# A change to a kernel

A Trainium2 kernel in raw Bass for eight cores. Each change is traced through the code before it is run; then its result is given, and at the end why.

## The reference

~~~python
import math
import jax, jax.numpy as jnp
from jax import lax
import numpy as np
D_MODEL = 2048
BATCH = 4
SEQ = 4096
DEPTH = 1
N_DIFF_HEADS = 6
HEAD_DIM = 128
V_HEAD_DIM = 2 * HEAD_DIM
ATTN_QK_WIDTH = N_DIFF_HEADS * 2 * HEAD_DIM
ATTN_V_WIDTH = N_DIFF_HEADS * V_HEAD_DIM
LAYER_INDEX = 1
LAMBDA_INIT = 0.8 - 0.6 * math.exp(-0.3 * (LAYER_INDEX - 1))
Q_BLOCK = 128
ROPE_THETA = 500000.0
ROT_DIM = HEAD_DIM // 4
N_FOURIER_GROUPS = 4
FOURIER_GROUP_DIM = 128
FOURIER_WIDTH = N_FOURIER_GROUPS * FOURIER_GROUP_DIM
Q_END = ATTN_QK_WIDTH
K_END = Q_END + ATTN_QK_WIDTH
V_END = K_END + ATTN_V_WIDTH
F_END = V_END + FOURIER_WIDTH
GA_END = F_END + D_MODEL
GF_END = GA_END + D_MODEL
IN_WIDTH = GF_END
D_FF = ((8 * D_MODEL // 3 + 255) // 256) * 256
RMS_EPS = 1e-5
kernel_name = "gated_diffattn_fnet_hybrid_block"
def rmsnorm(x, g):
    xf = x.astype(jnp.float32)
    y = xf * lax.rsqrt(jnp.mean(xf * xf, axis=-1, keepdims=True) + RMS_EPS)
    return (y * g.astype(jnp.float32)).astype(x.dtype)
def rope_tables(seq_len, dtype):
    pos = jnp.arange(seq_len, dtype=jnp.float32)
    inv_freq = ROPE_THETA ** (-jnp.arange(0, ROT_DIM, 2, dtype=jnp.float32) / ROT_DIM)
    ang = pos[:, None] * inv_freq[None, :]
    cos = jnp.cos(ang)[None, :, None, None, :].astype(dtype)
    sin = jnp.sin(ang)[None, :, None, None, :].astype(dtype)
    return cos, sin
def partial_rope(x, cos, sin):
    xr, xp = x[..., :ROT_DIM], x[..., ROT_DIM:]
    x1, x2 = xr[..., : ROT_DIM // 2], xr[..., ROT_DIM // 2:]
    rot = jnp.concatenate([x1 * cos - x2 * sin, x2 * cos + x1 * sin], axis=-1)
    return jnp.concatenate([rot, xp], axis=-1)
def diff_attention(q, k, v, lam):
    b, s = q.shape[0], q.shape[1]
    n_blk = s // Q_BLOCK
    scale = 1.0 / math.sqrt(HEAD_DIM)
    qb = jnp.moveaxis(q.reshape(b, n_blk, Q_BLOCK, N_DIFF_HEADS, 2, HEAD_DIM), 1, 0)
    def one_block(qblk):
        sc = jnp.einsum('bqhcd,bkhcd->bhcqk', qblk, k).astype(jnp.float32) * scale
        p = jax.nn.softmax(sc, axis=-1)
        a = (p[:, :, 0] - lam * p[:, :, 1]).astype(v.dtype)
        return jnp.einsum('bhqk,bkhe->bqhe', a, v)
    o = lax.map(one_block, qb)
    return jnp.moveaxis(o, 0, 1).reshape(b, s, N_DIFF_HEADS, V_HEAD_DIM)
def fourier_mix(f):
    ff = jnp.fft.fft2(f.astype(jnp.float32), axes=(1, 3), norm="ortho")
    return jnp.real(ff).astype(f.dtype)
def setup_inputs(seed: int = 0) -> dict:
    key = jax.random.key(seed)
    ks = jax.random.split(key, 16)
    f32 = jnp.float32
    def dense(k, fan_in, fan_out):
        return jax.random.normal(k, (fan_in, fan_out), f32) * fan_in ** -0.5
    return {
        "x": jax.random.normal(ks[0], (BATCH, SEQ, D_MODEL), f32),
        "g_mix": 1.0 + 0.02 * jax.random.normal(ks[1], (D_MODEL,), f32),
        "w_in": dense(ks[2], D_MODEL, IN_WIDTH),
        "lambda_q1": 0.1 * jax.random.normal(ks[3], (HEAD_DIM,), f32),
        "lambda_k1": 0.1 * jax.random.normal(ks[4], (HEAD_DIM,), f32),
        "lambda_q2": 0.1 * jax.random.normal(ks[5], (HEAD_DIM,), f32),
        "lambda_k2": 0.1 * jax.random.normal(ks[6], (HEAD_DIM,), f32),
        "g_subln": 1.0 + 0.02 * jax.random.normal(ks[7], (V_HEAD_DIM,), f32),
        "w_attn_branch": dense(ks[8], ATTN_V_WIDTH, D_MODEL),
        "w_four_branch": dense(ks[9], FOURIER_WIDTH, D_MODEL),
        "w_out": dense(ks[10], D_MODEL, D_MODEL),
        "g_ffn": 1.0 + 0.02 * jax.random.normal(ks[11], (D_MODEL,), f32),
        "w_gate": dense(ks[12], D_MODEL, D_FF),
        "w_up": dense(ks[13], D_MODEL, D_FF),
        "w_down": dense(ks[14], D_FF, D_MODEL),
        "g_final": 1.0 + 0.02 * jax.random.normal(ks[15], (D_MODEL,), f32),
    }
def reference(x, g_mix, w_in, lambda_q1, lambda_k1, lambda_q2, lambda_k2, g_subln,
              w_attn_branch, w_four_branch, w_out, g_ffn, w_gate, w_up, w_down, g_final):
    b, s, _ = x.shape
    cos, sin = rope_tables(s, x.dtype)
    lam = (jnp.exp(jnp.sum(lambda_q1.astype(jnp.float32) * lambda_k1.astype(jnp.float32)))
           - jnp.exp(jnp.sum(lambda_q2.astype(jnp.float32) * lambda_k2.astype(jnp.float32)))
           + LAMBDA_INIT)
    for _ in range(DEPTH):
        h = rmsnorm(x, g_mix)
        z = h @ w_in
        q = z[..., :Q_END].reshape(b, s, N_DIFF_HEADS, 2, HEAD_DIM)
        k = z[..., Q_END:K_END].reshape(b, s, N_DIFF_HEADS, 2, HEAD_DIM)
        v = z[..., K_END:V_END].reshape(b, s, N_DIFF_HEADS, V_HEAD_DIM)
        f = z[..., V_END:F_END].reshape(b, s, N_FOURIER_GROUPS, FOURIER_GROUP_DIM)
        gate_a = jax.nn.sigmoid(z[..., F_END:GA_END])
        gate_f = jax.nn.sigmoid(z[..., GA_END:GF_END])
        q = partial_rope(q, cos, sin)
        k = partial_rope(k, cos, sin)
        o = diff_attention(q, k, v, lam)
        o = rmsnorm(o, g_subln) * (1.0 - LAMBDA_INIT)
        branch_a = o.reshape(b, s, ATTN_V_WIDTH) @ w_attn_branch
        fm = fourier_mix(f).reshape(b, s, FOURIER_WIDTH)
        branch_f = fm @ w_four_branch
        merged = gate_a * branch_a + gate_f * branch_f
        x = x + merged @ w_out
        h2 = rmsnorm(x, g_ffn)
        x = x + (jax.nn.silu(h2 @ w_gate) * (h2 @ w_up)) @ w_down
    return rmsnorm(x, g_final)
~~~

## The kernel

This version passes the check below. Parts that the changes do not touch are left out, as marked.

~~~python
import contextlib
import math
import numpy as np
import ml_dtypes
import concourse.bass as bass
import concourse.mybir as mybir
from concourse.bass_utils import run_bass_kernel_spmd
F32 = mybir.dt.float32
BF16 = mybir.dt.bfloat16
AF = mybir.ActivationFunctionType
ALU = mybir.AluOpType
AX = mybir.AxisListType
D = 2048
S_FULL = 4096
T_OWN = 2048
NH = 6
# ... lines 17 to 35 left out
        key = ('dma', op.sem) if op.is_dma else op.eng
# ... lines 37 to 41 left out
class Sched:
# ... lines 43 to 65 left out
    def _add_wait(self, op, d, kind, force=False):
        w = self.waited[op.eng]
        if d.is_dma:
            key = ('dma', d.sem)
# ... lines 70 to 73 left out
            op.waits.append((key, val, None))
        else:
# ... lines 76 to 83 left out
            op.waits.append((key, None, d))
    def _deps(self, op, reads, writes):
# ... lines 86 to 102 left out
        for d, kind in deps:
            if d is op or (kind == 'waw' and op.is_dma and d.is_dma and op.sem == d.sem):
# ... lines 105 to 114 left out
    def op(self, eng, fn, reads=(), writes=()):
        o = self._new(eng, fn, False, None)
        self._deps(o, reads, writes)
        return o
    def dma(self, eng, fn, reads=(), writes=(), sem=None):
        self.dma_cnt[sem] = self.dma_cnt.get(sem, 0) + 1
        o = self._new(eng, fn, True, sem)
        o.dval = self.dma_cnt[sem]
        self._deps(o, reads, writes)
        return o
# ... lines 125 to 140 left out
    def emit(self):
# ... lines 142 to 148 left out
        with contextlib.ExitStack() as st:
# ... lines 150 to 167 left out
            def _(eng):
                run('pe', eng)
            @block.scalar
            def _(eng):
                run('act', eng)
            @block.vector
            def _(eng):
                run('dve', eng)
            @block.gpsimd
            def _(eng):
                run('pool', eng)
            @block.sync
            def _(eng):
                run('sp', eng)
def build_nc(dbg=False, stop_after=None):
    nc = bass.Bass("TRN2", target_bir_lowering=False)
    S = Sched(nc)
    def din(name, shape):
        return nc.dram_tensor(name, shape, F32, kind="ExternalInput").ap()
    def dscr(name, shape, dt):
        kind = "ExternalOutput" if (dbg and name in dbg) else "Internal"
        return nc.dram_tensor(name, shape, dt, kind=kind).ap()
    xT = din("xT", [16, 128, S_FULL])
    w_z = din("w_z", [68, 128, 16, 128])
# ... lines 192 to 197 left out
    sgn = din("sgn", [128, 1])
# ... lines 199 to 202 left out
    rope_c = din("rope_c", [128, S_FULL])
    rope_s = din("rope_s", [128, S_FULL])
    dft_c = nc.dram_tensor("dft_c", [T_OWN, 1024], BF16, kind="ExternalInput").ap()
    dft_s = nc.dram_tensor("dft_s", [T_OWN, 1024], BF16, kind="ExternalInput").ap()
    dft_cd = din("dft_cd", [128, 4, 128])
    out = nc.dram_tensor("out", [16, 128, T_OWN], F32, kind="ExternalOutput").ap()
    q_scr = dscr("q_scr", [12, 128, T_OWN], BF16)
# ... lines 210 to 215 stand in the diff
    yT_scr = dscr("yT_scr", [4, 128, 4, 512], BF16)
    x2_scr = dscr("x2_scr", [16, 4, 128, 512], F32)
    x3_scr = dscr("x3_scr", [16, 2, 128, 512], F32)
# ... lines 219 to 225 stand in the diff
        S.op('pe', lambda e: e.transpose(out=o, in_=i, identity=idn), reads, writes)
    def act(o, i, func, reads, writes, scale=1.0, bias=None, accum=None):
        kw = {}
        if bias is not None:
            kw['bias'] = bias
        if accum is not None:
            kw['accum_out'] = accum
        S.op('act', lambda e: e.activation(out=o, in_=i, func=func, scale=scale, **kw), reads, writes)
    def tt(eng, o, a, b, op, reads, writes):
        S.op(eng, lambda e: e.tensor_tensor(out=o, in0=a, in1=b, op=op), reads, writes)
    def ts(eng, o, a, s1, s2, op0, op1, reads, writes):
        if s2 is None:
            S.op(eng, lambda e: e.tensor_scalar(out=o, in0=a, scalar1=s1, scalar2=None, op0=op0), reads, writes)
        else:
            S.op(eng, lambda e: e.tensor_scalar(out=o, in0=a, scalar1=s1, scalar2=s2, op0=op0, op1=op1), reads, writes)
    def stt(eng, o, a, s, b, op0, op1, reads, writes):
        S.op(eng, lambda e: e.scalar_tensor_tensor(out=o, in0=a, scalar=s, in1=b, op0=op0, op1=op1), reads, writes)
    def cp(eng, o, i, reads, writes):
        if eng == 'act':
            S.op('act', lambda e: e.copy(out=o, in_=i), reads, writes)
        else:
            S.op(eng, lambda e: e.tensor_copy(out=o, in_=i), reads, writes)
    def recip(o, i, reads, writes):
        S.op('dve', lambda e: e.reciprocal(out=o, in_=i), reads, writes)
    def dma(q, o, i, reads, writes, sem):
        S.dma(q, lambda e: e.dma_start(out=o, in_=i), reads, writes, sem)
    def bcast_rows(ap_row, n):
        return bass.AP(ap_row.tensor, ap_row.offset, [[0, 128], [1, n]])
    def load_kblock(q, tile3, src3, k_tot, t0, tn, reads, writes, sem, ksplit=4):
        for k0 in range(0, k_tot, ksplit):
            k1 = min(k_tot, k0 + ksplit)
            dma(q, tile3[:, k0:k1, :], src3[k0:k1, :, t0:t0 + tn].rearrange("k p t -> p k t"), reads, writes, sem)
    def store_kblock(q, dst3, tile3, k_tot, t0, tn, reads, writes, sem, ksplit=4):
        for k0 in range(0, k_tot, ksplit):
            k1 = min(k_tot, k0 + ksplit)
            dma(q, dst3[k0:k1, :, t0:t0 + tn].rearrange("k p t -> p k t"), tile3[:, k0:k1, :], reads, writes, sem)
    def load_blk(q, tile3, scr4, blk, k_tot, reads, writes, sem, ksplit=8):
        for k0 in range(0, k_tot, ksplit):
            k1 = min(k_tot, k0 + ksplit)
            dma(q, tile3[:, k0:k1, :], scr4[blk, :, k0:k1, :], reads, writes, sem)
    def store_blk(q, scr4, tile3, blk, k_tot, reads, writes, sem, ksplit=8):
        for k0 in range(0, k_tot, ksplit):
            k1 = min(k_tot, k0 + ksplit)
            dma(q, scr4[blk, :, k0:k1, :], tile3[:, k0:k1, :], reads, writes, sem)
    def load_w(tile3, w2, r0, k_tot, c0, cn, writes, sem, ksplit=4):
        for k0 in range(0, k_tot, ksplit):
            k1 = min(k_tot, k0 + ksplit)
            dma('pool', tile3[:, k0:k1, :],
                w2[r0 + k0 * 128:r0 + k1 * 128, c0:c0 + cn].rearrange("(k p) n -> p k n", p=128), [], writes, sem)
    es = contextlib.ExitStack()
    def sb(name, shape, dt):
        return es.enter_context(nc.sbuf_tensor(name, shape, dt))
    def ps(name, shape, dt=F32):
        return es.enter_context(nc.psum_tensor(name, shape, dt))
    phase_tiles = []
    def T(name="t"):
        t = S.tile(name)
        phase_tiles.append(t)
        return t
    def Ts(n, name="t"):
        return [T(name) for _ in range(n)]
    def end_phase():
        nonlocal es
        S.barrier(phase_tiles)
# ... lines 290 to 297 left out
    if not stop('A'):
        hopf = [sb(f"b_h{i}", [128, 8, 2, 1024], F32) for i in range(2)]
        hop = [b[:].rearrange("p k a n -> p (k a n)").bitcast(BF16).rearrange("p (k c n) -> p k c n", k=8, c=8) for b in hopf]
        t_hop = [[Ts(8) for _ in range(8)] for _ in range(2)]
# ... lines 302 to 306 left out
        sqb = [sb(f"b_sq{i}", [128, 512], F32) for i in range(3)]; t_sqb = Ts(3)
        rpb = sb("b_rp", [128, 2, 1024], F32); t_rp = T()
        acc = sb("b_a", [128, 1024], F32); ta = Ts(2)
        gm = sb("b_gm", [128, 16], F32); sg = sb("b_sg", [128, 1], F32); onesb = sb("b_on", [128, 128], F32); epb = sb("b_ep", [128, 1], F32); t_c = T()
        pz = [ps(f"b_pz{i}", [128, 512]) for i in range(8)]; t_pz = Ts(8)
        cnt = {'wr': 0, 'wc': 0, 'out': 0, 'tm': 0, 'sq': 0, 'ws': 0, 'pz': 0}
        def rget(key, bufs, tiles):
            j = cnt[key] % len(bufs)
            cnt[key] += 1
            return bufs[j], tiles[j], f"b_{key}{j}"
        dma('sp', gm[:], g_mix, [], [t_c], 'b_g')
# ... lines 318 to 342 stand in the diff
                bw += [(w_f[0], w_f[1]), (w_f[2], w_f[3])]
            else:
                prev = [x for x in plan[:i] if x[0] == 'u']
                if not prev or prev[-1][2] != m:
                    bw += [(w_z[m[0]], w_z[m[1]])]
        bws = {'i': 0, 'u': 0}
        bslot = {}
        def bw_issue(n=1):
            for _ in range(n):
# ... lines 352 to 356 left out
                for q_ in range(2):
                    dst = b[:, 2 * q_:2 * q_ + 2, :, :].rearrange("p a k n -> p (a k n)")
# ... lines 359 to 361 left out
        def bw_next():
            i = bws['u']
            bws['u'] += 1
            return bslot.pop(i)
# ... lines 366 to 368 left out
            return pz[j], t_pz[j]
        def form_gen(P, hold=()):
            Hf, H, th = hopf[P % 2], hop[P % 2], t_hop[P % 2]
            nx = [0]
            def x_issue(upto, rd=()):
                while nx[0] < min(upto, 16):
                    i = nx[0]
# ... lines 376 to 386 stand in the diff
                    if i == 0:
                        act(acc[:, sl], src, AF.Square, tsrc, [ta[j]])
                    else:
                        b, t, _ = rget('sq', sqb, t_sqb)
                        act(b[:], src, AF.Square, tsrc, [t])
                        if prev is not None:
                            tt('dve', *prev)
                        prev = (acc[:, sl], acc[:, sl], b[:], ALU.add, [t, ta[j]], [ta[j]])
                    yield
            tt('dve', *prev)
            yield
            for j in range(2):
                PR, tpr = pzget()
                S.op('pe', lambda e, PR=PR, j=j: e.matmul(PR[:], lhsT=onesb[:], rhs=acc[:, j * 512:(j + 1) * 512], start=True, stop=True), [t_c, ta[j]], [tpr])
                act(acc[:, j * 512:(j + 1) * 512], PR[:], AF.Ln, [tpr, t_c], [ta[j]], scale=1.0 / D, bias=epb[:, 0:1])
                act(acc[:, j * 512:(j + 1) * 512], acc[:, j * 512:(j + 1) * 512], AF.Exp, [ta[j]], [ta[j]], scale=-0.5)
            yield
            ts('dve', acc[:, 512:1024], acc[:, 512:1024], sg[:, 0:1], None, ALU.mult, None, [ta[1], t_c], [ta[1]])
            for k in range(8):
                t_ = th[k]
                for a in range(2):
                    gk = gm[:, k + 8 * a:k + 8 * a + 1]
                    dst = H[:, k, 4 * a:4 * a + 2, :].rearrange("p c n -> p (c n)")
                    stt('dve', dst, Hf[:, k, a, :], gk, acc[:], ALU.mult, ALU.mult, t_[4 * a:4 * a + 4] + [t_c] + ta, t_[4 * a:4 * a + 4])
                yield
# ... lines 412 to 419 stand in the diff
            if what == 1:
                b, t, _ = rget('ws', wsb, t_ws)
                tt('dve', b[:].rearrange("p k n -> p (k n)"), V[:, 0, :], V[:, 3, :], ALU.add, [tw], [t])
                return {1: (b[:], t)}
            b, t, _ = rget('wc', wcb, t_wc)
            o = b[:].rearrange("p q k n -> p q (k n)")
            if what == 5:
                tt('dve', o, V[:, 0:3:2, :], V[:, 1:4:2, :], ALU.add, [tw], [t])
                return {5: (b[:, 0], t), 2: (b[:, 1], t)}
            tt('dve', o, V[:, 1:3, :], V[:, 3::-3, :], ALU.subtract, [tw], [t])
            return {7: (b[:, 0], t), 6: (b[:, 1], t)}
        def rope(src, tsrc, P, j, dst, tdst):
            pc, tpc, _ = rget('tm', tmb, t_tm)
            px, tpx, _ = rget('tm', tmb, t_tm)
            sl = slice(j * 512, (j + 1) * 512)
# ... lines 435 to 438 left out
        def dest(m, P):
            c0 = P * 1024
# ... lines 441 to 452 left out
        bg = {'g': None, 'rate': 0.0, 'acc': 0.0}
        def step(all_=False):
            bg['acc'] += bg['rate']
            while bg['g'] is not None and (all_ or bg['acc'] >= 1.0):
                bg['acc'] -= 1.0
                try:
                    next(bg['g'])
                except StopIteration:
                    bg['g'] = None
                    bg['acc'] = 0.0
# ... lines 463 to 469 stand in the diff
        for i_, _ in enumerate(form_gen(0)):
            if i_ in (16, 24):
                bw_issue(1)
        units = [i for i, x in enumerate(plan) if x[0] == 'u']
        cur = None
        comb = {}
        rp_cur = [None]
# ... lines 477 to 481 left out
        for i, (kd, P, m) in enumerate(plan):
            H = hop[P % 2]
            th = t_hop[P % 2]
            if kd == 'f':
# ... lines 486 to 488 left out
                for tp_ in range(2):
                    O, tO, so = rget('out', outb, t_out)
                    for q in range(2):
                        sl = slice((tp_ * 2 + q) * 128, (tp_ * 2 + q + 1) * 128)
# ... lines 493 to 505 left out
            ops = {3: (cur[0][:, 0], cur[1]), 4: (cur[0][:, 3], cur[1]), **comb}
            hidx = {2: 0, 5: 5, 1: 3, 3: 7, 4: 4, 6: 2, 7: 6}
            nu = [x for x in units if x > i]
            nxt = None
            fresh = False
            if nu:
                fresh = plan[nu[0]][2] != m
# ... lines 513 to 527 stand in the diff
                rope_load(P)
            B1, B2, B3, B4 = [pzget() for _ in range(4)]
            def prod(n, bk, first):
                Wn, twn = ops[n]
                Pb, tp = bk
                c = hidx[n]
                for k in range(8):
                    mm(Pb[:], Wn[:, k, :], H[:, k, c, :], first and k == 0, k == 7, [twn, th[k][c]], [tp], True)
            X, tX, _ = rget('tm', tmb, t_tm)
            Y, tY, _ = rget('tm', tmb, t_tm)
# ... lines 538 to 583 left out
            for O, tO, so, mi in ((O1, tO1, so1, m[0]), (O2, tO2, so2, m[1])):
                _, dst, td = dest(mi, P)
                late.append(lambda O=O, tO=tO, so=so, dst=dst, td=td: store(O, tO, so, dst, td))
            if nu:
                _, Pn, mn = plan[nu[0]]
                if mn[0] < 24 and mn[0] % 12 < 6 and rp_cur[0] != Pn:
                    rope_load(Pn)
            if nu and fresh:
                bw_issue(1)
                if nxt:
                    cur, comb = nxt, ncomb
                else:
                    cur = None
        for f_ in late:
# ... lines 598 to 631 stand in the diff
        S.op('dve', lambda e: e.reduce_sum(out=lam_s[:, 1:2], in_=lam_w[:, 1, :], axis=AX.X), [t_lam], [t_lam])
        act(lam_s[:, 2:4], lam_s[:, 0:2], AF.Exp, [t_lam], [t_lam])
        tt('dve', lam_s[:, 4:5], lam_s[:, 3:4], lam_s[:, 2:3], ALU.subtract, [t_lam], [t_lam])
        ts('dve', lam_s[:, 5:6], lam_s[:, 4:5], -LAMBDA_INIT, None, ALU.add, None, [t_lam], [t_lam])
        ts('dve', gss[:], gsb[:], 1.0 - LAMBDA_INIT, None, ALU.mult, None, [t_gs], [t_gs])
        neg_lam = lam_s[:, 5:6]
        scale = 1.0 / math.sqrt(128.0)
        csteps = [(h, qb) for h in range(NH) for qb in range(4)]
        def rows_of(i):
            r = [(2 * (i // 4), (i % 4) * 16, 0, 16), (2 * (i // 4), 64 + (i % 4) * 16, 16, 16)]
            a = i * 96
            done_ = 0
            while done_ < 96:
                z, o = (a + done_) // 128, (a + done_) % 128
                n = min(128 - o, 96 - done_)
# ... lines 647 to 756 stand in the diff
        tab = [[sb(f"d_t{i}{w}", [128, 16, 512], BF16) for w in range(2)] for i in range(2)]; t_tab = [Ts(2) for _ in range(2)]
        cdb = sb("d_cd", [128, 4, 128], BF16); cdf = sb("d_cdf", [128, 4, 128], F32); t_cd = T()
        xs_ = [sb(f"d_x{i}", [128, 4, 512], BF16) for i in range(2)]; t_xs_ = Ts(2)
        a2 = [sb(f"d_a{i}", [128, 2, 512], F32) for i in range(2)]; t_a2 = [Ts(2) for _ in range(2)]
        yst = [sb(f"d_y{i}", [128, 2, 512], BF16) for i in range(2)]; t_y = Ts(2)
        pab = [ps(f"d_pab{i}", [128, 512]) for i in range(6)]; t_pab = Ts(6)
        py = [ps(f"d_py{i}", [128, 512]) for i in range(2)]; t_py = Ts(2)
        for c0 in range(0, 16, 8):
            dma('sp', fsb[:, c0:c0 + 8, :], f_scr[c0 * 128:(c0 + 8) * 128, :].rearrange("(c p) n -> p c n", p=128), d_f, [t_f], 'd_f')
        dma('sp', cdf[:], dft_cd, [], [t_cd], 'd_cd')
# ... lines 767 to 774 left out
        for rb in range(2):
            for g in range(4):
                X = xs_[gi % 2]; tX = t_xs_[gi % 2]
                for w in range(2):
                    PP = []
                    for hf in range(2):
                        P = pab[bi % 6]; tp = t_pab[bi % 6]; bi += 1
# ... lines 782 to 799 left out
    K1 = 1024
    BASE = 16512
    def at(name, off, shape, dt):
        return nc.alloc_sbuf_tensor_at(name, shape, dt, offset=BASE + off)
    def rt(name, off, size):
        return S.region(name, off, off + size)
    class Ring:
        def __init__(self, name, off, n, shape, dt, step):
            self.name = name; self.n = n; self.off = off; self.step = step
            self.buf = [at(f"{name}{i}", off + i * step, shape, dt) for i in range(n)]
            self.t = [rt(f"{name}{i}", off + i * step, step) for i in range(n)]
            self.i = 0
        def get(self):
            j = self.i % self.n
            self.i += 1
            return self.buf[j], self.t[j], f"{self.name}{j}"
# ... lines 816 to 822 left out
    CST = 212832 - 1024 - 8 * K1
    g_ffn_s = at("k_gffn", CST, [128, 16], F32)
    g_fin_s = at("k_gfin", CST + 64, [128, 16], F32)
    eps_s = at("k_eps", CST + 128, [128, 1], F32)
    ones_f = at("k_ones", CST + 256, [128, 128], F32)
    t_cst = rt("k_cst", CST, 1024)
    Rb = at("k_R", CST + 1024, [128, 4, 512], F32)
    t_R = [rt("k_R", CST + 1024 + i * 2048, 2048) for i in range(4)]
    dma('sp', g_ffn_s[:], g_ffn, [], [t_cst], 'k_cst')
    dma('sp', g_fin_s[:], g_final, [], [t_cst], 'k_cst')
# ... lines 833 to 839 stand in the diff
    for p in range(2):
        for dc in range(16):
            wq.append((w_o[dc], 16))
    for p in range(2):
        for ff in range(44):
            wq.append((w_gu[ff][:, 0:16, :], 16))
            wq.append((w_gu[ff][:, 16:32, :], 16))
        for dc in range(16):
            wq.append((w_dn[dc][:, 0:16, :], 16))
            wq.append((w_dn[dc][:, 16:32, :], 16))
# ... lines 850 to 865 left out
    for _ in range(6):
        w_issue()
    on_all = at("e_on", 0, [128, 4, 12, 512], BF16)
    y_all = at("e_y", 48 * K1, [128, 4, 4, 512], BF16)
    t_on_ = [rt("e_on", i * 12 * K1, 12 * K1) for i in range(4)]
    t_y_ = [rt("e_y", 48 * K1 + i * 4 * K1, 4 * K1) for i in range(4)]
    mT = at("e_m", 64 * K1, [128, 4, 16, 512], BF16)
    t_mT = [[rt("e_m", 64 * K1 + (tb * 16 + k) * K1, K1) for k in range(16)] for tb in range(4)]
    gring = Ring("eg", 128 * K1, 2, [128, 2, 4, 512], BF16, 8 * K1)
    xring = Ring("ex", 144 * K1, 4, [128, 512], F32, 2 * K1)
# ... lines 876 to 883 stand in the diff
        dma('sp', on_all[:, tb, :, :], oT_scr[tb], [d_oT[tb]], [t_on_[tb]], f"e_on{tb}")
        dma('sp', y_all[:, tb, :, :], yT_scr[tb], [d_yT[tb]], [t_y_[tb]], f"e_y{tb}")
    for dc in range(16):
        W, tw = w_next()
        G, tg = g_cur
        if dc + 1 < 16:
            g_cur = load_gates(dc + 1)
        for tb in range(4):
            PA, tpa = bank()
            PF, tpf = bank()
            for k in range(12):
                mm(PA[:], W[:, k, :], on_all[:, tb, k, :], k == 0, k == 11, [tw, t_on_[tb]], [tpa])
            for k in range(4):
                mm(PF[:], W[:, 12 + k, :], y_all[:, tb, k, :], k == 0, k == 3, [tw, t_y_[tb]], [tpf])
            M1, t1, _ = te.get()
            M2, t2, _ = te.get()
            tt('dve', M1[:], PA[:], G[:, 0, tb, :], ALU.mult, [tpa, tg], [t1])
# ... lines 901 to 906 stand in the diff
    def make_R(tb, pb):
        P, tp = pb
        S.op('pe', lambda e: e.matmul(P[:], lhsT=ones_f[:], rhs=Rb[:, tb, :], start=True, stop=True), [t_cst, t_R[tb]], [tp])
    def fin_R(tb, pb):
        P, tp = pb
        act(Rb[:, tb, :], P[:], AF.Ln, [tp, t_cst], [t_R[tb]], scale=1.0 / D, bias=eps_s[:, 0:1])
        act(Rb[:, tb, :], Rb[:, tb, :], AF.Exp, [t_R[tb]], [t_R[tb]], scale=-0.5)
    def ssq_acc(tb, xv, tx, first, ring):
        if first:
            act(Rb[:, tb, :], xv, AF.Square, [tx], [t_R[tb]])
        else:
            q, tq, _ = ring.get()
# ... lines 919 to 932 left out
    def h_form(p, k):
        th = h_state['t']
        tmpb, t_tb, _ = tmp.get()
# ... lines 936 to 939 left out
        for (kk, j, dst, td) in ((k, 0, B11, th[0][k]), (k + 8, 1, B22, th[1][k]), (k, 1, B12, t_tb), (k + 8, 0, B21, t_tb)):
# ... lines 941 to 957 left out
    for i, (p, dc, j) in enumerate(seq):
# ... lines 959 to 963 left out
        X, tx = xl.pop((p, dc, j))
        P, tp = bank()
# ... lines 966 to 971 left out
        if j == 1:
            w_issue()
            if p == 1:
                if dc == 1:
                    for q in range(2):
                        pb = bank()
# ... lines 978 to 985 left out
    for q in range(2, 4):
        pb = bank()
        make_R(q, pb)
        fin_R(q, pb)
    aT = at("g_a", 64 * K1, [128, 44, 1024], BF16)
    x3T = at("h_x3", 0, [128, 16, 1024], F32)
    fin_q = []
    def fin_one(dc, j):
        v, tv, sv = tmp.get()
# ... lines 995 to 1000 left out
    def combine(g, u, lst):
# ... lines 1002 to 1006 left out
        for n in lst:
            x, y, op, rd = spec[n]
            b, t, _ = wcr.get()
# ... lines 1010 to 1012 left out
    for hf in range(2):
# ... lines 1014 to 1018 left out
        for ff in range(44):
# ... lines 1020 to 1023 left out
            def prod(n, bk, first, last):
                Wn, twn = ops[n]
                P, tp = bk
# ... lines 1027 to 1031 left out
            X, tX, _ = gr.get()
            Y, tY, _ = gr.get()
            Z, tZ, _ = tmp.get()
# ... lines 1035 to 1068 left out
        for dc in range(16):
            ws = [w_next() for _ in range(3)]
            x2b = []
            for j in range(2):
                v, tv, sv = tmp.get()
# ... lines 1074 to 1077 left out
            for j in range(2):
                P, tp = bank()
# ... lines 1080 to 1082 left out
                v, tv = x2b[j]
# ... lines 1084 to 1095 left out
        for j in range(2):
            pb = bank()
# ... lines 1098 to 1102 left out
        for dc in range(16):
# ... lines 1104 to 1189 left out
~~~

## The check

Each version is built for the chip and then run in the instruction-level simulator with its race detector on. The run must end, and the outputs must be finite and agree with the reference within bounds. A version can fail by a data race, a semaphore race, a deadlock, NaN or inf, wrong values, a read of memory that it has not written, or a refusal by the build. The simulator fills memory that was never written with NaN and refuses most reads of bytes that still belong to an earlier tile.

## Change 1, to the kernel above

~~~diff
--- before.py
+++ after.py
@@ -210,6 +210,8 @@
     k_scr = dscr("k_scr", [12, 128, S_FULL], BF16)
     vT_scr = dscr("vT_scr", [12, 128, S_FULL], BF16)
     f_scr = dscr("f_scr", [T_OWN, F_W], BF16)
+    hT_scr = dscr("hT_scr", [2, 128, 16, 512], BF16)
+    z_scr = dscr("z_scr", [32, 2, 128, 512], F32)
     ga_scr = dscr("ga_scr", [4, 128, 16, 512], BF16)
     gf_scr = dscr("gf_scr", [4, 128, 16, 512], BF16)
     oT_scr = dscr("oT_scr", [4, 128, 12, 512], BF16)
@@ -219,7 +221,7 @@
     def dtiles(n):
         return S.tiles(n, "dr")
     d_qT = dtiles(2); d_kT = dtiles(4); d_v = dtiles(4); d_f = dtiles(4)
-    d_ga = dtiles(4); d_gf = dtiles(4); d_oT = dtiles(4); d_yT = dtiles(4)
+    d_hT = dtiles(2); d_z = dtiles(2); d_ga = dtiles(4); d_gf = dtiles(4); d_oT = dtiles(4); d_yT = dtiles(4)
     def mm(o, l, r, st, sp, reads, writes, cont=False):
         S.op('pe', lambda e: e.matmul(o, lhsT=l, rhs=r, start=st, stop=sp, skip_group_check=cont), reads, writes)
     def tr(o, i, idn, reads, writes):
@@ -318,25 +320,27 @@
         dma('sp', sg[:], sgn, [], [t_c], 'b_g')
         S.op('dve', lambda e: e.memset(onesb[:], 1.0), [], [t_c])
         S.op('dve', lambda e: e.memset(epb[:], EPS), [], [t_c])
-        NA = 15
         own = list(range(12))
         for i in range(6):
             own += [12 + 2 * i, 13 + 2 * i]
         own_m = [(2 * i, 2 * i + 1) for i in range(34)]
-        oth_m = [(2 * i, 2 * i + 1) for i in range(6, 18)]
-        def schedule(P0, ms, a, b):
-            n = len(ms)
-            seq_ = [('u', P0, m) for m in ms[:a]]
-            seq_.insert(1, ('f', P0, None))
-            a_ = [('u', P0 + 1, m) for m in ms[:a]]
-            a_.insert(1, ('f', P0 + 1, None))
-            seq_ += a_
-            for m in ms[a:n - b]:
-                seq_ += [('u', P0, m), ('u', P0 + 1, m)]
-            seq_ += [('u', P0, m) for m in ms[n - b:]]
-            seq_ += [('u', P0 + 1, m) for m in ms[n - b:]]
-            return seq_
-        plan = schedule(0, own_m, NA, NA) + schedule(2, oth_m, 12, 0)
+        gates_m = own_m[18:]
+        oth_m = [(2 * i, 2 * i + 1) for i in list(range(12, 18)) + list(range(9, 12)) + list(range(6, 9))]
+        sh_m = own_m[12:16]
+        tail_m = own_m[16:18] + own_m[9:12] + own_m[3:6] + own_m[0:3] + own_m[6:9]
+        plan = [('u', 0, m) for m in gates_m]
+        plan.insert(1, ('f', 0, None))
+        for m in sh_m:
+            plan += [('u', 0, m), ('u', 1, m)]
+        plan.append(('f', 1, None))
+        plan += [('u', 0, m) for m in tail_m]
+        plan += [('u', 1, m) for m in tail_m[::-1]]
+        for P_ in (2, 3):
+            plan += [('u', P_, m) for m in oth_m]
+            plan.append(('f', P_, None))
+        first_of = {}
+        for x in plan:
+            first_of.setdefault(x[1], x)
         bw = []
         for i, (kd, P, m) in enumerate(plan):
             if kd == 'f':
@@ -376,11 +380,13 @@
                     k, a = i % 8, i // 8
                     dma('sp', Hf[:, k, a, :], xT[i, :, P * 1024:(P + 1) * 1024], list(rd), th[k][4 * a:4 * a + 4], f'b_x{P % 2}_{i}')
                     nx[0] += 1
-            x_issue(7, hold)
+            la = 7 if P == 0 else 4
+            x_issue(la, hold)
             prev = None
+            pend = []
             for i in range(16):
                 k, a = i % 8, i // 8
-                x_issue(i + 8)
+                x_issue(i + la + 1)
                 for j in range(2):
                     sl = slice(j * 512, (j + 1) * 512)
                     src, tsrc = Hf[:, k, a, sl], th[k][4 * a + 2 * j:4 * a + 2 * j + 2]
@@ -412,8 +418,20 @@
                 Hk = H[:, k, :, :]
                 tt('dve', Hk[:, 3, :], Hk[:, 0, :], Hk[:, 5, :], ALU.add, [t_[0], t_[5]], [t_[3]])
                 tt('dve', Hk[:, 2:7:4, :], Hk[:, 0:6:5, :], Hk[:, 1:5:3, :], ALU.add, [t_[0], t_[1], t_[4], t_[5]], [t_[2], t_[6]])
-                tt('dve', Hk[:, 7:3:-3, :], Hk[:, 1:5:3, :], Hk[:, 5::-5, :], ALU.subtract, [t_[0], t_[1], t_[4], t_[5]], [t_[7], t_[4]])
+                def last(Hk=Hk, t_=t_):
+                    tt('dve', Hk[:, 7:3:-3, :], Hk[:, 1:5:3, :], Hk[:, 5::-5, :], ALU.subtract, [t_[0], t_[1], t_[4], t_[5]], [t_[7], t_[4]])
+                if P == 1:
+                    for a in range(2):
+                        dma('sp', hT_scr[:, :, k + 8 * a, :].rearrange("t p n -> p t n"), Hk[:, 4 * a:4 * a + 2, :], t_[4 * a:4 * a + 2], d_hT, f'b_hs{k % 2}')
+                    pend.append(last)
+                    if len(pend) > 2:
+                        pend.pop(0)()
+                else:
+                    last()
                 yield
+            for f_ in pend:
+                f_()
+            yield
         def combine_b(w, what):
             W, tw = w
             V = W[:].rearrange("p q k n -> p q (k n)")
@@ -463,7 +481,7 @@
         def start_form(P, n, hold=()):
             step(True)
             bg['g'] = form_gen(P, hold)
-            bg['rate'] = 51.0 / (4 * n - 3)
+            bg['rate'] = 52.0 / (4 * n - 3)
             bg['acc'] = 1.0
             step()
         bw_issue(1)
@@ -513,15 +531,14 @@
                 if fresh and not any(plan[q][0] == 'f' for q in range(i, nu[0])):
                     nxt = bw_next()
             ncomb = {}
-            if P % 2 == 1 and m == (own_m if P == 1 else oth_m)[0]:
+            if (kd, P, m) == first_of[P]:
                 step(True)
-            if i == units[0]:
-                start_form(1, NA - 1, (t_hop[0][7][4],))
-            elif P == 1 and m == own_m[-NA]:
-                start_form(2, NA)
-            elif P == 2 and m == oth_m[0]:
-                step(True)
-                start_form(3, 12)
+                if P == 0:
+                    start_form(1, 15, (t_hop[0][7][4],))
+                elif P == 2:
+                    start_form(3, 12)
+            if P == 1 and m == tail_m[-1]:
+                start_form(2, 13)
             kinds = (dest(m[0], P)[0], dest(m[1], P)[0])
             is_rope = kinds[0] in ('q', 'k') and (m[0] % 12) < 6
             if is_rope and rp_cur[0] != P:
@@ -598,34 +615,41 @@
             f_()
         end_phase()
     if not stop('A') and not stop('B'):
-        kT = [sb(f"c_k{i}", [128, 2, S_FULL], BF16) for i in range(2)]; t_k = Ts(2)
-        vh = [sb(f"c_v{i}", [128, 32, 256], BF16) for i in range(2)]; t_v = Ts(2)
+        kT = [sb(f"c_k{i}", [128, 2, S_FULL], BF16) for i in range(2)]; t_k = [Ts(2) for _ in range(2)]
+        vb = sb("c_v", [128, 32, 256], BF16); t_v = Ts(4)
         qh = [sb(f"c_q{i}", [128, 2, 512], BF16) for i in range(2)]; t_q = Ts(2)
+        p1b = [sb(f"c_p1{i}", [128, S_FULL], BF16) for i in range(3)]; t_p1 = [Ts(2) for _ in range(3)]
+        p2b = [sb(f"c_p2{i}", [128, S_FULL], BF16) for i in range(2)]; t_p2 = [Ts(2) for _ in range(2)]
+        aT = [sb(f"c_a{i}", [128, 32, 512], BF16) for i in range(2)]; t_aT = [[Ts(4) for _ in range(2)] for _ in range(2)]
+        hg = sb("c_h", [128, 16, 512], BF16); t_hg = T()
+        wg = [sb(f"c_w{i}", [128, 16, 128], BF16) for i in range(3)]; t_wg = Ts(3)
+        zo = [sb(f"c_z{i}", [128, 512], F32) for i in range(3)]; t_zo = Ts(3)
+        lac = [sb(f"c_l{i}", [128, 2, 4], F32) for i in range(2)]; t_lac = Ts(2)
+        rl = [sb(f"c_r{i}", [128, 4], F32) for i in range(2)]; t_rl = Ts(2)
         ones = sb("c_ones", [128, 128], BF16); t_ones = T()
-        pT4 = sb("c_p4", [128, 8, 512], BF16); t_p = Ts(8)
-        gs2 = [sb(f"c_gs2{i}", [128, 2, 512], BF16) for i in range(2)]; t_gs2 = Ts(2)
-        gs1 = [sb(f"c_gs1{i}", [128, 512], BF16) for i in range(2)]; t_gs1 = Ts(2)
         lam_in = sb("c_lam", [128, 4, 128], F32); t_lam = T()
         lam_w = sb("c_lamw", [128, 2, 128], F32)
         lam_s = sb("c_lams", [128, 8], F32)
         gsb = sb("c_gs", [128, 2], F32); gss = sb("c_gss", [128, 2], F32); t_gs = T()
         epsb = sb("c_eps", [128, 1], F32)
-        rr = sb("c_rr", [128, 512], F32); t_rr = T()
-        oa = sb("c_oa", [128, 2, 512], F32); t_oa = T()
-        ob = sb("c_ob", [128, 2, 512], F32); t_ob = T()
         oo = sb("c_oo", [128, 2, 512], F32); t_oo = T()
         sq = sb("c_sq", [128, 2, 512], BF16); t_sq = T()
         rstd = sb("c_rstd", [128, 512], F32); t_rstd = T()
-        ssb = sb("c_ssb", [128, 512], F32); t_ssb = T()
+        sgc = sb("c_sg", [128, 1], F32)
         on = [sb(f"c_on{i}", [128, 2, 512], BF16) for i in range(2)]; t_on = Ts(2)
-        psc = [ps(f"c_sc{i}", [128, 512]) for i in range(3)]; t_sc = Ts(3)
-        pacc = [[ps(f"c_acc{s}{j}", [128, 512]) for j in range(2)] for s in range(2)]
-        t_acc = [Ts(2) for _ in range(2)]
-        psm = ps("c_psm", [128, 512]); t_psm = T()
+        psc = [ps(f"c_sc{i}", [128, 1024]) for i in range(2)]; t_sc = Ts(2)
+        pacc = [ps(f"c_acc{j}", [128, 512]) for j in range(2)]; t_acc = Ts(2)
+        pg = [ps(f"c_pg{j}", [128, 512]) for j in range(2)]; t_pg = Ts(2)
+        pgi = [0]
+        def pgget():
+            j = pgi[0] % 2
+            pgi[0] += 1
+            return pg[j], t_pg[j]
         S.op('dve', lambda e: e.memset(ones[:], 1.0), [], [t_ones])
         S.op('dve', lambda e: e.memset(epsb[:], EPS), [], [t_gs])
         dma('sp', lam_in[:].rearrange("p a b -> p (a b)"), bass.AP(lams.tensor, 0, [[0, 128], [1, 512]]), [], [t_lam], 'c_lam')
         dma('sp', gsb[:], g_sub, [], [t_gs], 'c_gs')
+        dma('sp', sgc[:], sgn, [], [t_gs], 'c_gs')
         tt('dve', lam_w[:, 0, :], lam_in[:, 0, :], lam_in[:, 1, :], ALU.mult, [t_lam], [t_lam])
         tt('dve', lam_w[:, 1, :], lam_in[:, 2, :], lam_in[:, 3, :], ALU.mult, [t_lam], [t_lam])
         S.op('dve', lambda e: e.reduce_sum(out=lam_s[:, 0:1], in_=lam_w[:, 0, :], axis=AX.X), [t_lam], [t_lam])
@@ -647,110 +671,153 @@
                 r.append((2 * z + 1 if z < 3 else 6 + z - 3, o, 32 + done_, n))
                 done_ += n
             return r
-        def c_load_kv(h):
+        def c_load_k(h):
             b = h % 2
             for c in range(2):
                 for (m, o, p0, n) in rows_of(2 * h + c):
-                    dma('sp', kT[b][p0:p0 + n, c, :], k_scr[m, o:o + n, :], d_kT, [t_k[b]], f'c_k{b}')
-            for c0 in range(0, 32, 8):
-                S.dma('sp', lambda e, c0=c0: e.dma_start_transpose(out=vh[b][:, c0:c0 + 8, :], in_=vT_scr[2 * h:2 * h + 2, :, c0 * 128:(c0 + 8) * 128].rearrange("a p n -> (a p) n")),
-                      d_v, [t_v[b]], f'c_v{b}')
+                    dma('sp', kT[b][p0:p0 + n, c, :], k_scr[m, o:o + n, :], d_kT, [t_k[b][c]], f'b_x1_{4 + 2 * b + c}')
+        def c_load_v(h, j):
+            S.dma('sp', lambda e: e.dma_start_transpose(out=vb[:, 8 * j:8 * j + 8, :], in_=vT_scr[2 * h:2 * h + 2, :, j * 1024:(j + 1) * 1024].rearrange("a p n -> (a p) n")),
+                  d_v, [t_v[j]], f'b_x1_{j}')
         def c_load_q(si):
             h, qb = csteps[si]
             for c in range(2):
                 for (m, o, p0, n) in rows_of(2 * h + c):
                     dma('sp', qh[si % 2][p0:p0 + n, c, :], q_scr[m, o:o + n, qb * 512:(qb + 1) * 512], [d_qT[qb // 2]], [t_q[si % 2]], f'c_q{si % 2}')
-        c_load_kv(0)
-        c_load_q(0)
-        items = [(si, c, kc) for si in range(len(csteps)) for c in range(2) for kc in range(32)]
-        def rec_S(i):
-            si, c, kc = items[i]
+        NG = len(csteps) * 32
+        def rec_S(G):
+            si, r = G // 32, G % 32
+            qt, c, ch = r // 8, (r // 4) % 2, r % 4
+            h = csteps[si][0]
+            for n in range(2):
+                k0 = ch * 1024 + n * 512
+                mm(psc[G % 2][:, n * 512:(n + 1) * 512], qh[si % 2][:, c, qt * 128:(qt + 1) * 128], kT[h % 2][:, c, k0:k0 + 512], True, True,
+                   [t_k[h % 2][c], t_q[si % 2]], [t_sc[G % 2]])
+        def rec_exp(G):
+            it, r = G // 8, G % 8
+            c, ch = r // 4, r % 4
+            P, tp = (p1b[it % 3], t_p1[it % 3]) if c == 0 else (p2b[it % 2], t_p2[it % 2])
+            act(P[:, ch * 1024:(ch + 1) * 1024], psc[G % 2][:], AF.Exp, [t_sc[G % 2]], [tp[ch // 2], t_lac[it % 2]], scale=scale,
+                accum=lac[it % 2][:, c, ch:ch + 1])
+        def combine_p(it):
+            si, qt = it // 4, it % 4
+            L, tL = lac[it % 2], t_lac[it % 2]
+            R, tR = rl[it % 2], t_rl[it % 2]
+            P1, tp1 = p1b[it % 3], t_p1[it % 3]
+            P2, tp2 = p2b[it % 2], t_p2[it % 2]
+            S.op('dve', lambda e: e.reduce_sum(out=R[:, 0:2], in_=L[:], axis=AX.X), [tL], [tR])
+            recip(R[:, 2:4], R[:, 0:2], [tR], [tR])
+            ts('dve', R[:, 3:4], R[:, 3:4], neg_lam, None, ALU.mult, None, [tR, t_lam], [tR])
+            for hf in range(2):
+                sl = slice(hf * 2048, (hf + 1) * 2048)
+                ts('dve', P2[:, sl], P2[:, sl], R[:, 3:4], None, ALU.mult, None, [tR, tp2[hf]], [tp2[hf]])
+                ts('dve', P1[:, sl], P1[:, sl], R[:, 2:3], None, ALU.mult, None, [tR, tp1[hf]], [tp1[hf]])
+                tt('dve', P1[:, sl], P1[:, sl], P2[:, sl], ALU.add, [tp1[hf], tp2[hf]], [tp1[hf]])
+                A, tA = aT[si % 2], t_aT[si % 2][hf][qt]
+                S.dma('sp', lambda e, A=A, P1=P1, sl=sl, hf=hf, qt=qt: e.dma_start_transpose(out=A[:, 16 * hf:16 * hf + 16, qt * 128:(qt + 1) * 128], in_=P1[:, sl]),
+                      [tp1[hf]], [tA], f'b_x0_{(si % 2) * 8 + qt * 2 + hf}')
+        def pv_gen(si):
             h, qb = csteps[si]
-            mm(psc[i % 3][:], kT[h % 2][:, c, kc * 128:(kc + 1) * 128], qh[si % 2][:, c, :], True, True,
-               [t_k[h % 2], t_q[si % 2]], [t_sc[i % 3]])
-        def epi1a(si):
+            A, tA = aT[si % 2], t_aT[si % 2]
+            for kc in range(32):
+                for j in range(2):
+                    mm(pacc[j][:], vb[:, kc, j * 128:(j + 1) * 128], A[:, kc, :], kc == 0, kc == 31, [t_v[kc // 8]] + tA[kc // 16], [t_acc[j]])
+                    yield
+                if qb == 3 and h + 1 < NH and kc % 8 == 7:
+                    c_load_v(h + 1, kc // 8)
             for j in range(2):
-                stt('dve', oo[:, j, :], ob[:, j, :], neg_lam, oa[:, j, :], ALU.mult, ALU.add, [t_ob, t_oa, t_lam], [t_oo])
-        def epi1b(si):
-            act(sq[:].rearrange("p a b -> p (a b)"), oo[:].rearrange("p a b -> p (a b)"), AF.Square, [t_oo], [t_sq])
-        def epi2a(si, pb, tpb):
+                cp('dve', oo[:, j, :], pacc[j][:], [t_acc[j]], [t_oo])
+            tt('dve', sq[:].rearrange("p a b -> p (a b)"), oo[:].rearrange("p a b -> p (a b)"), oo[:].rearrange("p a b -> p (a b)"), ALU.mult, [t_oo], [t_sq])
+            epi.append([si, 6])
+        epi = []
+        def epilogue(si):
+            h, qb = csteps[si]
+            PB, tpb = pgget()
             for j in range(2):
-                mm(pb[:], ones[:], sq[:, j, :], j == 0, j == 1, [t_ones, t_sq], [tpb])
-            cp('dve', ssb[:], pb[:], [tpb], [t_ssb])
-        def epi2b(si):
-            act(rstd[:], ssb[:], AF.Ln, [t_ssb, t_gs], [t_rstd], scale=1.0 / 256.0, bias=epsb[:, 0:1])
+                mm(PB[:], ones[:], sq[:, j, :], j == 0, j == 1, [t_ones, t_sq], [tpb])
+            act(rstd[:], PB[:], AF.Ln, [tpb, t_gs], [t_rstd], scale=1.0 / 256.0, bias=epsb[:, 0:1])
             act(rstd[:], rstd[:], AF.Exp, [t_rstd], [t_rstd], scale=-0.5)
-        def epi2c(si):
-            h, qb = csteps[si]
             ON = on[si % 2]; ton = t_on[si % 2]
             for j in range(2):
                 stt('dve', ON[:, j, :], oo[:, j, :], gss[:, j:j + 1], rstd[:], ALU.mult, ALU.mult, [t_oo, t_gs, t_rstd], [ton])
             dma('sp', oT_scr[qb, :, 2 * h:2 * h + 2, :], ON[:], [ton], [d_oT[qb]], f'c_st{si % 2}')
-        def evac_a(si, c):
-            act(rr[:], psm[:], AF.Ln, [t_psm], [t_rr])
-            act(rr[:], rr[:], AF.Exp, [t_rr], [t_rr], scale=-1.0)
-        def evac_b(si, c):
-            dst = oa if c == 0 else ob
-            tdst = t_oa if c == 0 else t_ob
-            for j in range(2):
-                tt('dve', dst[:, j, :], pacc[c][j][:], rr[:], ALU.mult, [t_acc[c][j], t_rr], [tdst])
+        gl = [(b, m) for b in range(2) for m in range(32)]
+        gst = {'w': 0}
+        def gw_issue():
+            i = gst['w']
+            if i < len(gl):
+                gst['w'] += 1
+                dma('pool', wg[i % 3][:], w_z[36 + gl[i][1]], [], [t_wg[i % 3]], f'b_wr{i % 3}')
+        def hg_load(b):
+            dma('sp', hg[:], hT_scr[b], d_hT, [t_hg], 'c_h')
+        def gate_gen():
+            for i, (b, m) in enumerate(gl):
+                PG, tpg = pgget()
+                for k in range(16):
+                    mm(PG[:], wg[i % 3][:, k, :], hg[:, k, :], k == 0, k == 15, [t_wg[i % 3], t_hg], [tpg])
+                    if k < 15:
+                        yield
+                gw_issue()
+                Z, tZ = zo[i % 3], t_zo[i % 3]
+                if b == 0:
+                    cp('dve', Z[:], PG[:], [tpg], [tZ])
+                else:
+                    ts('dve', Z[:], PG[:], sgc[:, 0:1], None, ALU.mult, None, [tpg, t_gs], [tZ])
+                dma('sp', z_scr[m, b], Z[:], [tZ], [d_z[b]], f'b_x1_{8 + i % 3}')
+                if m == 31 and b == 0:
+                    hg_load(1)
+                    for _ in range(20):
+                        yield 1
+                yield
+        c_load_k(0)
+        c_load_q(0)
+        hg_load(0)
+        for j in range(4):
+            c_load_v(0, j)
+        for _ in range(3):
+            gw_issue()
+        gates = gate_gen()
+        pvq = []
+        gacc = 0.0
+        LAG = 12
         rec_S(0)
-        rec_S(1)
-        n_items = len(items)
-        pending_evac = None
-        pending_ones = None
-        for i, (si, c, kc) in enumerate(items):
+        for G in range(NG):
+            si, r = G // 32, G % 32
             h, qb = csteps[si]
-            if i + 2 < n_items:
-                rec_S(i + 2)
-            slot = i % 8
-            PT = pT4[:, slot, :]; tpp = t_p[slot]
-            V = vh[h % 2]; tv = t_v[h % 2]
-            ACC = pacc[c]; tacc = t_acc[c]
-            act(PT, psc[i % 3][:], AF.Exp, [t_sc[i % 3]], [tpp], scale=scale)
-            mm(ACC[0][:], V[:, kc, 0:128], PT, kc == 0, kc == 31, [tv, tpp], [tacc[0]])
-            mm(ACC[1][:], V[:, kc, 128:256], PT, kc == 0, kc == 31, [tv, tpp], [tacc[1]])
-            if c == 0 and kc == 0:
-                if qb == 0 and h + 1 < NH:
-                    c_load_kv(h + 1)
+            if G + 1 < NG:
+                rec_S(G + 1)
+            rec_exp(G)
+            if r == 1:
+                if qb == 1 and h + 1 < NH:
+                    c_load_k(h + 1)
                 if si + 1 < len(csteps):
                     c_load_q(si + 1)
-            if kc % 4 == 1 and pending_ones is not None:
-                pending_ones(); pending_ones = None
-            if kc == 4 and pending_evac is not None:
-                evac_a(*pending_evac)
-            if kc == 6 and pending_evac is not None:
-                evac_b(*pending_evac); pending_evac = None
-            if kc % 4 == 3:
-                base = slot - 3
-                gp = (kc // 4) % 2
-                tgrp = [t_p[base + u] for u in range(4)]
-                tt('dve', gs2[gp][:], pT4[:, base:base + 2, :], pT4[:, base + 2:base + 4, :], ALU.add, tgrp, [t_gs2[gp]])
-                tt('dve', gs1[gp][:], gs2[gp][:, 0, :], gs2[gp][:, 1, :], ALU.add, [t_gs2[gp]], [t_gs1[gp]])
-                def ones_mm(gp=gp, kc=kc):
-                    mm(psm[:], ones[:], gs1[gp][:], kc == 3, kc == 31, [t_ones, t_gs1[gp]], [t_psm])
-                pending_ones = ones_mm
-            if kc == 31:
-                pending_evac = (si, c)
-            if si > 0 and c == 0:
-                if kc == 9:
-                    epi1a(si - 1)
-                elif kc == 14:
-                    epi1b(si - 1)
-                elif kc == 20:
-                    epi2a(si - 1, psc[i % 3], t_sc[i % 3])
-                elif kc == 26:
-                    epi2b(si - 1)
-                elif kc == 30:
-                    epi2c(si - 1)
-        pending_ones()
-        evac_a(*pending_evac)
-        evac_b(*pending_evac)
-        epi1a(len(csteps) - 1)
-        epi1b(len(csteps) - 1)
-        epi2a(len(csteps) - 1, psc[0], t_sc[0])
-        epi2b(len(csteps) - 1)
-        epi2c(len(csteps) - 1)
+            if r % 8 == 7:
+                combine_p(G // 8)
+            if r == LAG and si > 0:
+                pvq.append(pv_gen(si - 1))
+            for _ in range(2):
+                if pvq:
+                    try:
+                        next(pvq[0])
+                    except StopIteration:
+                        pvq.pop(0)
+            gacc += 3.2 if G < 44 else 1.13
+            while gacc >= 1.0:
+                gacc -= 1.0
+                next(gates, None)
+            for e_ in list(epi):
+                e_[1] -= 1
+                if e_[1] <= 0:
+                    epilogue(e_[0])
+                    epi.remove(e_)
+        for _ in gates:
+            pass
+        for g_ in pvq + [pv_gen(len(csteps) - 1)]:
+            for _ in g_:
+                pass
+        for e_ in epi:
+            epilogue(e_[0])
         end_phase()
     if not stop('A') and not stop('B') and not stop('C'):
         fsb = sb("d_f", [128, 16, 512], BF16); t_f = T()
@@ -833,7 +900,8 @@
     S.op('dve', lambda e: e.memset(ones_f[:], 1.0), [], [t_cst])
     S.op('dve', lambda e: e.memset(eps_s[:], EPS), [], [t_cst])
     wring = Ring("wr", 152 * K1, 6, [128, 16, 128], BF16, 4 * K1)
-    tmp = Ring("tm", 190 * K1, 4, [128, 512], F32, 2 * K1)
+    zt = at("ez", 190 * K1, [128, 2, 2, 512], F32)
+    t_zt = [rt("ez", (190 + 4 * i) * K1, 4 * K1) for i in range(2)]
     wq = []
     for dc in range(16):
         wq.append((w_af[dc], 16))
@@ -876,8 +944,12 @@
     te = Ring("te", 176 * K1, 7, [128, 512], F32, 2 * K1)
     def load_gates(dc):
         b, t, s = gring.get()
-        dma('sp', b[:, 0, :, :], ga_scr[:, :, dc, :].rearrange("t p n -> p t n"), d_ga, [t], s)
-        dma('sp', b[:, 1, :, :], gf_scr[:, :, dc, :].rearrange("t p n -> p t n"), d_gf, [t], s)
+        dma('sp', b[:, 0, 0:2, :], ga_scr[0:2, :, dc, :].rearrange("t p n -> p t n"), d_ga, [t], s)
+        dma('sp', b[:, 1, 0:2, :], gf_scr[0:2, :, dc, :].rearrange("t p n -> p t n"), d_gf, [t], s)
+        for w in range(2):
+            dma('sp', zt[:, w, :, :], z_scr[16 * w + dc].rearrange("t p n -> p t n"), d_z, [t_zt[w]], f"ez{w}")
+        for w in range(2):
+            act(b[:, w, 2:4, :].rearrange("p t n -> p (t n)"), zt[:, w, :, :].rearrange("p t n -> p (t n)"), AF.Sigmoid, [t_zt[w]], [t])
         return b, t
     g_cur = load_gates(0)
     for tb in range(4):
@@ -901,6 +973,7 @@
             tt('dve', M2[:], PF[:], G[:, 1, tb, :], ALU.mult, [tpf, tg], [t2])
             tt('dve', mT[:, tb, dc, :], M1[:], M2[:], ALU.add, [t1, t2], [t_mT[tb][dc]])
         w_issue()
+    tmp = Ring("tm", 190 * K1, 4, [128, 512], F32, 2 * K1)
     d_x2t = [[S.tile("x2") for _ in range(4)] for _ in range(16)]
     d_x3t = [[S.tile("x3") for _ in range(2)] for _ in range(16)]
     d_outt = []
~~~

### Trace

1. Hunks in order.
 - Scratch: adds `hT_scr`, `z_scr`, `d_hT`, `d_z`.
 - Plan: P=0 gate units stay in phase B, P=1 gates leave it.
 - `form_gen`: lookahead 4 for P>0, stores of h for P=1 on `b_hs0/1`, third combination deferred through `pend`.
 - `start_form`: rate 52; new trigger points.
 - Phase C buffers: one `vb`, `p1b` x3, `p2b` x2, `aT` x2, `hg`, `wg` x3, `zo` x3, new PSUM split.
 - Phase C body: row scores, softmax by row, SBUF transpose into `aT`, generator `pv_gen`, delayed `epilogue`, `gate_gen`.
 - Phase E: `zt` at 190K, z loads on `ez0/1`, sigmoid there, `tmp` ring made later.

2. Stores of h. `Hk[:, 4 * a:4 * a + 2, :]` holds slots 0,1 (a=0) and 4,5 (a=1), i.e. features k and k+8, halves 0 and 1. Does the deferred `last` destroy slot 4 too early? It writes slots 7 and 4 and lists `t_[4]` among its writes, after the DMA that reads `t_[4]` was recorded, so a write-after-read is tracked. Stores alternate `b_hs0` and `b_hs1` with a common `d_hT`; differing sems are not exempted by the `waw` test, so k=2 is issued only after k=1 has landed. Half 1 was multiplied by `sg`; `gate_gen` multiplies by `sgc` for b=1, which undoes a sign.

3. Plan. `first_of[1]` is `('u',1,sh_m[0])`; `step(True)` finishes form 1 there. Form 2 starts at P=1, `m == tail_m[-1]`, the first of the reversed tail, after all P=0 units, so hop[0] is free in recorded order. Form 3 starts at the first P=2 unit, when P=1 units have all been recorded. The unit bodies and the weight issue are partly left out and cannot be judged.

4. PSUM in C: `psc` 2 x 4096 B = 4 banks, `pacc` 2, `pg` 2, total 8. Each score matmul writes 512 columns, one bank. Exactly full.

5. SBUF in C, bytes per partition: kT 32768, vb 16384, qh 4096, p1b 24576, p2b 16384, aT 65536, hg 16384, wg 12288, zo 6144: 194560. lac 64, rl 32, ones 256, lam_in 2048, lam_w 1024, lam_s 32, gsb/gss 16, epsb 4, oo 4096, sq 2048, rstd 2048, sgc 4, on 4096: 15768. Sum 210328. With `BASE = 16512` and 224 KiB = 229376, about 212,800 remain, so about 2,500 are spare even before small padding. It fits.

6. Transposes. Source `P1[:, sl]` is [128, 2048] bf16 and the target `[128, 16, 128]`: key block in the middle dimension, query last. Every transpose is issued on `sp`; the silent corruption that the Trainium skill's DMA page describes needs two streams, and here there is one.

7. `vb`. For qb=3, `c_load_v(h + 1, kc // 8)` follows the matmuls of kc%8==7, so chunk j is overwritten after its last recorded read. The next head's `pv_gen` comes after in the queue. The value buffer holds.

8. `aT` has two buffers, `aT[si % 2]`. Is every read of step s recorded before step s+2 writes? `pv_gen(si-1)` is appended at `r == LAG`, LAG=12. For s=0: appended at step 1, r=12. Two `next` calls per G: r=12..31 gives 20 x 2 = 40; step 2, r=0..6 gives 7 x 2 = 14; total 54 matmuls, kc 0..26 both j. At step 2, r=7, `if r % 8 == 7: combine_p(G // 8)` runs before the `next` calls. It is it=8, si=2, qt=0, buffer `aT[0]`, and it records transposes into both halves, columns 0:128. The matmuls of kc 27..31 for step 0 are recorded only after that.

9. What do those matmuls read? They list `tA[kc // 16]`, whose qt=0 tile was last written by step 2's transpose. The scheduler therefore makes them wait for the new data. Ten matmuls of step 0 read query tile 0 of step 2 for keys 3456..4095. Ordered, so no race; initialised, so no NaN; wrong. The transpose waits only on earlier recorded work, so no cycle arises from it.

10. The middle trip is the same or worse: a generator needs 65 `next` calls (64 yields and the StopIteration), while a step supplies 64. The lag grows by one call per step, and by late steps the finish passes r=15, so qt=1 is struck too. About 5/32 of the keys of at least one query tile in four carry another query's weights, for every step up to 21.

11. Last trip of `oo`. The loop ends at step 23, r=31, with `pv_gen(22)` in the queue, at most 40 calls in. Then `for g_ in pvq + [pv_gen(len(csteps) - 1)]` drains 22 and then 23. Each ends by writing `oo` and `sq` and appending to `epi`. Only afterwards does `for e_ in epi: epilogue(e_[0])` run. So `epilogue(22)` reads the `oo` and `sq` of step 23. Head 5, qb=2 is stored with the values of qb=3: 512 tokens of one head plainly wrong. This is a second fault, independent of the first.

12. In mid-run the same pair is safe: the countdown is 6 and the next end is about 32 G later.

13. `gate_gen`: `wg` slot i%3 is refilled after its 16 matmuls; `hg_load(1)` follows the last read of b=0. `PG` alternates, and one epilogue inside a gate group takes the other bank. z index `16 * w + dc` matches m 0..15 for gate a and 16..31 for gate f. Sound.

14. Phase E: `te` ends at 176K+14K=190K, `zt` covers 190K..198K, below CST (203616). `act` writes `[t]` after the DMAs into t, and DVE reads t. `tmp` is a region made later over `zt`; the region code is left out. Semaphore names: 5 added (`b_hs0/1`, `c_h`, `ez0/1`), 4 removed (`c_k0/1`, `c_v0/1`), net one; the total cannot be formed.

15. Weighing. Steps 8 and 11 hold on every schedule because they lie in recorded program order. Both give finite values. RMS norm over o makes the relative error of the touched heads large (roughly half for the mixed rows), and branch a enters the residual beside x of unit size, so an error of several percent or more is expected over a quarter of the tokens. Forecast: the build and run should finish and the comparison should fail. The residual chances are a loose bound, or an unseen scheduler rule failing first.

Verdict before the run: it gives wrong values (chance of passing: 5 in 100).

### Result

The version gave wrong values.

~~~text
output 0 (4, 4096, 2048): relative error 1.856e-01 (under 2e-2 is asked for); farthest at (3, 1153, 1010): 1.085452675819397 for -0.7271749973297119
~~~

## Trying a fix

Steps 8 to 11 found both faults. The message's 1.856e-01 against 2e-2 is the finite, wrong result they predict; token 1153 is likely in step 11's qb=2. The repair must end `pv_gen(s)` before step s+2's first `combine_p` and run each drained `epilogue` before the next generator.

~~~diff
--- before.py
+++ after.py
@@ -797,5 +797,5 @@
             if r == LAG and si > 0:
                 pvq.append(pv_gen(si - 1))
-            for _ in range(2):
+            for _ in range(3):
                 if pvq:
                     try:
@@ -817,6 +817,7 @@
             for _ in g_:
                 pass
-        for e_ in epi:
-            epilogue(e_[0])
+            for e_ in epi:
+                epilogue(e_[0])
+            epi.clear()
         end_phase()
     if not stop('A') and not stop('B') and not stop('C'):
~~~

Three calls per G give 60 calls from r=12 to r=31 and 6 by r=1 of step s+2; all 65 are recorded before `combine_p` at r=7, and no lag accumulates. The drain now stores step 22 before `oo` is rewritten. No buffer or semaphore is added, and each wait still points to earlier recorded work. The main risk is another numerical fault in left-out unit code, hidden by these two. Chance of passing: 89 in 100.

The patched version passed the check.

The run confirms that the two hunks together remove the wrong values; neither was tested alone, and the patched version was not run on a chip. The patch cures both faults: it moves recorded work to where its data still stand, and adds no wait of its own. The demand that `pv_gen(s)` end before the first `combine_p` of step s+2 was a little too strict: its 64 matmuls must be recorded by then, but the 65th call reads no `aT`. It gives up the even spread of two `next` calls per G: from r=2 to r=11 no value matmuls are recorded. Tying token 1153 to qb=2 rests on left-out lines.

## Why change 1 failed

Dependencies follow recorded order, as the calls to `_deps` at record time indicate (most of its body is left out), so a read recorded after the next write of its buffer is ordered behind the new data: wrong values without a race. Before the change, both value matmuls stood directly after the exp that filled their `pT4` slot, and the loop recorded `epi2c(si - 1)` before the last step's epilogue began. A chip should read the same wrong data, since the recorded program is wrong (not run).

The trace in hindsight. The forecast was right, by the real cause. Steps 8 and 11 decided it, and both hold when recounted.

Step 10 is false in one figure. "About 5/32 of the keys" is exact only for step 0, and the share grows with each step. Step 21's generator starts 21 calls late, leaving 31 of 64 matmuls for query tile 0, nearly half the keys; from step 7 on, tile 1 is hit as well. Steps 7 to 21 cover every `qb`, so step 15's "a quarter of the tokens" is too low: tiles 0 and 1 are half of each query block.

The SBUF sum of 210328 recounts, with about 2,500 bytes spare. The result settles the doubt about a loose bound. Steps 2, 3 and 14 leaned partly on left-out scheduler, unit or region lines; the patched version, which keeps those hunks, supports them in the simulator only.

To carry over. When generators feed work into a recorded program over a double buffer, count the `next` calls and check that the last read of a buffer is recorded before its next write; the StopIteration call of each generator counts too, since it delays the one behind it. Also check that the final drain consumes each single-buffered result before the next generator overwrites it.
